# A change to a kernel

A Trainium2 kernel in raw Bass. Each change is traced through the code before it is run; then its result is given, and at the end why.

## The inputs

From the reference program:

~~~python
D_MODEL = 1024
BATCH = 1
SEQ = 512
DEPTH = 2
CHUNK = 64
Q_BLOCK = 128
EPS = 1e-6
D_PLE = 256
D_FF = 2816
A_HEADS = 8
A_KV_HEADS = 2
A_HEAD_DIM = 64
A_WINDOW = 128
A_WINDOW_CHUNKS = A_WINDOW // CHUNK
S5_CH = 256
S5_GROUP = 16
S5_GROUPS = S5_CH // S5_GROUP
S5_STATE = 64
C_HEADS = 8
C_HEAD_DIM = 64
C_Q_RANK = 256
C_KV_RANK = 128
IDX_HEADS = 4
IDX_DIM = 64
TOPK_MAX = 256
D_HEADS = 4
D_HEAD_DIM = 64
EV_WIDTHS = (A_HEADS * A_HEAD_DIM, A_KV_HEADS * A_HEAD_DIM, A_KV_HEADS * A_HEAD_DIM, S5_CH)
EV_IN = A_HEADS * A_HEAD_DIM + 2 * A_KV_HEADS * A_HEAD_DIM + S5_CH
EV_OUT = A_HEADS * A_HEAD_DIM + S5_CH
OD_WIDTHS = (C_Q_RANK, C_KV_RANK, IDX_DIM, IDX_HEADS,
             2 * D_HEADS * D_HEAD_DIM, 2 * D_HEADS * D_HEAD_DIM, 2 * D_HEADS * D_HEAD_DIM)
OD_IN = C_Q_RANK + C_KV_RANK + IDX_DIM + IDX_HEADS + 6 * D_HEADS * D_HEAD_DIM
OD_OUT = C_HEADS * C_HEAD_DIM + 2 * D_HEADS * D_HEAD_DIM
kernel_name = 'hybrid_streaming_encoder'
~~~

The reference program's inputs, by name, type and shape:

~~~text
x: float32 [1, 512, 1024]
p: float32 [2, 1, 512, 256]
norms: float32 [2, 4, 1024]
ffn_w_gate: float32 [2, 2, 1024, 2816]
ffn_w_up: float32 [2, 2, 1024, 2816]
ffn_w_down: float32 [2, 2, 2816, 1024]
ple_w_gate: float32 [2, 1024, 1024]
ple_w_proj: float32 [2, 256, 1024]
ev_w_in: float32 [1, 1024, 1024]
ev_w_out: float32 [1, 768, 1024]
a_sinks: float32 [1, 8]
s5_lam_re: float32 [1, 16, 64]
s5_lam_im: float32 [1, 16, 64]
s5_log_dt: float32 [1, 16]
s5_b_re: float32 [1, 16, 64, 16]
s5_b_im: float32 [1, 16, 64, 16]
s5_c_re: float32 [1, 16, 16, 64]
s5_c_im: float32 [1, 16, 16, 64]
s5_d: float32 [1, 16, 16]
s5_w_glu: float32 [1, 256, 256]
od_w_in: float32 [1, 1024, 1988]
od_w_out: float32 [1, 1024, 1024]
c_q_norm: float32 [1, 256]
c_kv_norm: float32 [1, 128]
c_w_uq: float32 [1, 256, 512]
c_w_uk: float32 [1, 128, 8, 64]
c_w_uv: float32 [1, 128, 8, 64]
c_w_qidx: float32 [1, 256, 256]
d_lam_q1: float32 [1, 64]
d_lam_k1: float32 [1, 64]
d_lam_q2: float32 [1, 64]
d_lam_k2: float32 [1, 64]
d_head_norm: float32 [1, 128]
final_norm: float32 [1024]
~~~

## The kernel

This version passes the check below. Parts that the changes do not touch are left out, as marked.

~~~python
from contextlib import ExitStack
import math
import concourse.bass as bass
from concourse import mybir
F32 = mybir.dt.float32
F32R = mybir.dt.float32r
I32 = mybir.dt.int32
ACT = mybir.ActivationFunctionType
ALU = mybir.AluOpType
AX_X = mybir.AxisListType.X
MULT, ADD, SUB = ALU.mult, ALU.add, ALU.subtract
P = 128
D = 1024
T = 512
FF = 2816
KD = D // P
NF = FF // P
# ... lines 18 to 21 left out
GROUP = 4
# ... lines 23 to 35 left out
S5_J = S5_G // 2
S5_L = 8
# ... lines 38 to 46 stand in the diff
PLE_ORDER = ("P0", "G0", "G1", "G2", "G3", "G4", "P1", "G5", "G6", "G7")
LENGTHS = (FFN_UP + FFN_DOWN, EV_IN, EV_OUT, FFN_UP + FFN_DOWN, len(PLE_ORDER),
           FFN_UP + FFN_DOWN, OD_IN, OD_OUT, FFN_UP + FFN_DOWN, len(PLE_ORDER))
STARTS = tuple(sum(LENGTHS[:i]) for i in range(len(LENGTHS) + 1))
# ... lines 51 to 72 left out
STEPS = ROUNDS + 2
# ... lines 74 to 94 left out
def encoder(nc, A, out):
    with ExitStack() as ctx:
# ... lines 97 to 99 left out
        def sem(name):
            return ctx.enter_context(nc.semaphore(name))
# ... lines 102 to 111 left out
        square, at_square = sb("square", [P, 2, T])
        std, at_std = sb("std", [P, T])
        sumsq, at_sumsq = sb("sumsq", [P, T])
        rstd, _ = sb("rstd", [P, T])
        ident, _ = sb("ident", [P, P])
        ones, _ = sb("ones", [P, P])
# ... lines 118 to 223 left out
        first_sq = over("first_sq", [P, KD, T], free_lo)
# ... lines 225 to 230 left out
        chunk_used = sem("chunk_used")
# ... lines 232 to 235 left out
        const_ready = sem("const_ready")
        h_ready = sem("h_ready")
        x_hi_ready = sem("x_hi_ready")
        x_lo_ready = sem("x_lo_ready")
# ... lines 240 to 246 stand in the diff
        p_loaded = sem("p_loaded")
        p_hi_ready = sem("p_hi_ready")
# ... lines 249 to 255 left out
        end = {n: sem(f"end_{n}") for n in ("square", "sums", "std", "rstd", "diag", "spread",
# ... lines 257 to 259 left out
        fast = {n: sem(f"fast_{n}") for n in (
            "x_gained", "x_normed", "x_sums", "x_hi", "x_ready", "w_sums", "t_hi",
            "t_ready", "product", "copied")}
# ... lines 263 to 291 left out
        def turn_of(first, j, i=0):
            return i + (first + j) // SLOTS
        def split_hi(act, first, j, i=0):
            if isinstance(i, int) and first + 4 * i + j >= CHUNKS:
                return
            slot = slot_of(first, j)
            act.wait_ge(raw_loaded[slot], turn_of(first, j, i) * 16 + 16)
            if not isinstance(i, int) or first + 4 * i + j >= SLOTS:
                act.wait_ge(chunk_used, i * 4 + (first + j - SLOTS + 1))
            act.activation(w_hi[:, slot], raw[:, slot], ACT.Copy).then_inc(hi_ready, 1)
        def split_lo(dve, first, j, i=0):
            if isinstance(i, int) and first + 4 * i + j >= CHUNKS:
                return
            slot = slot_of(first, j)
            dve.wait_ge(hi_ready, i * 4 + (first + j + 1))
# ... lines 307 to 313 stand in the diff
            t4 = t2 + 1 + b % 2
            return {"own": slice(turn, turn + 2), "B11": turn, "B21": turn + 1,
                    "T13": slice((turn + 2), (turn + 4)), "T1": turn + 2, "T3": turn + 3,
                    "T24": slice(t2, t4 + 1, t4 - t2), "T2": t2, "T4": t4,
# ... lines 318 to 320 left out
        def quarter(a, o):
            rows = slice(0, KH) if o == 4 else slice(KH, KD)
# ... lines 323 to 325 left out
        def tiles_before(n, k):
            return KD * (n - 1) + k + 1
# ... lines 328 to 334 stand in the diff
                dve.wait_ge(h_loaded[k // 2], 16)
            dve.scalar_tensor_tensor(out=x_lo[:, k], in0=h[:, k], scalar=gains[:, n, k:k + 1],
                                     in1=x_hi[:, k].bitcast(F32), op0=MULT, op1=SUB)\
               .then_inc(x_lo_ready, 1)
        def reciprocal_root(dve, n):
            dve.wait_ge(std_ready, n + 1)
            dve.reciprocal(rstd[:], std[:]).then_inc(rstd_ready, 1)
            dve.wait_ge(rstd_ready, n + 1)
        def act_low(dve, f, t):
            dve.wait_ge(ffn_sems["act_hi_ready"], t + 1 + NF * f)
            span = slice(t * T, (t + 1) * T)
            dve.tensor_tensor(act_lo[:, span], act_f[:, span], act_hi[:, span].bitcast(F32), SUB)\
               .then_inc(ffn_sems["act_ready"], 1)
        def tiles_split(j):
# ... lines 349 to 354 stand in the diff
                   .then_inc(s["gate_scaled"], 1)
            def up(t):
                dve.wait_ge(chunk_used, first + 2 * t + 2)
                dve.tensor_tensor(t2[:, t % 2], ps[:, PLAIN_BANKS[t][1]], rstd[:], MULT)\
                   .then_inc(s["up_scaled"], 1)
            def plain_product(t):
                dve.wait_ge(s["up_scaled"], t + 1 + NF * f)
                dve.wait_ge(s["silu_done"], t + 1 + NF * f)
                dve.tensor_tensor(act_f[:, t * T:(t + 1) * T], t2[:, t % 2], t1[:, t % 2], MULT)\
                   .then_inc(s["prod_done"], 1)
            def normalised(pair):
                rows = slice(2 * pair, 2 * pair + 2)
                dve.wait_ge(fast["x_gained"], KD * f + 2 * pair + 2)
                dve.tensor_tensor(xn[:, rows], xn[:, rows],
                                  rstd[:].unsqueeze(1).to_broadcast([P, 2, T]), MULT)\
                   .then_inc(fast["x_normed"], 1)
            def weight_sums(i, b):
# ... lines 372 to 378 left out
                dve.wait_ge(fast["w_sums"], counted(3, f, i, b, 1))
                dve.tensor_tensor(w_sum[:, 2], w_sum[:, 0], own[:, 3], ADD)\
                   .then_inc(fast["w_sums"], 1)
                dve.wait_ge(fast["w_sums"], counted(3, f, i, b, 2))
                dve.tensor_tensor(w_sum[:, 3], w_sum[:, 2], own[:, 1], ADD)\
                   .then_inc(fast["w_sums"], 1)
# ... lines 385 to 392 stand in the diff
                slot = slot_of(first, 2 * b)
                at = halves_of(first, b)[("own", "B22")[which]]
                src = raw_half[:, 2 * slot:2 * slot + 2] if which == 0 else raw_half[:, 2 * slot + 3]
                dve.wait_ge(hi_ready, i * 4 + (first + 2 * b + which + 1))
                dve.tensor_tensor(wf_lo[:, at], src, wf_hi[:, at].bitcast(F32), SUB)\
                   .then_inc(split_ready, 1)
            def gate_left(i, b):
                dve.wait_ge(fast["product"], counted(5, f, i, b, 4))
                dve.wait_ge(fast["copied"], counted(4, f, i, b, 1))
                dve.tensor_tensor(t1[:, b % 2, 0:HALF], ps[:, banks_of(b)[1], 0:HALF],
                                  part_sum[:, 0, HALF:], ADD).then_inc(s["gate_scaled"], 1)
            def up_right(i, b):
                dve.wait_ge(fast["copied"], counted(4, f, i, b, 4))
                dve.tensor_tensor(t2[:, b % 2, HALF:], part_sum[:, 3, HALF:], part_sum[:, 1, HALF:],
                                  ADD)
            def up_left(i, b):
                dve.wait_ge(chunk_used, i * 4 + (first + 2 * b + 1))
                dve.tensor_tensor(t2[:, b % 2, 0:HALF], ps[:, banks_of(b)[2], 0:HALF],
                                  part_sum[:, 2, HALF:], ADD).then_inc(s["up_scaled"], 1)
            def product(i, b):
                dve.wait_ge(s["up_scaled"], i * 2 + (b + 1) + NF * f)
                dve.wait_ge(s["silu_done"], i * 2 + (b + 1) + NF * f)
                dve.scalar_tensor_tensor(out=act_f[:, bass.ds((i * 2 + b) * T, T)],
                                         in0=t2[:, b % 2], scalar=-1.0, in1=t1[:, b % 2],
                                         op0=MULT, op1=MULT).then_inc(s["prod_done"], 1)
            def residual_sums():
                done = 4 * f
# ... lines 420 to 426 left out
                dve.wait_ge(fast["x_sums"], done + 1)
# ... lines 428 to 430 left out
                dve.wait_ge(fast["x_sums"], done + 3)
# ... lines 432 to 434 left out
            def residual_lo(o):
                dve.wait_ge(fast["x_hi"], 7 * f + o + 1)
                if o < 4:
                    dst, src, hi = xs_lo[:, o], x_sum[:, o], xs_hi[:, o]
                elif o == 4:
                    dst, src, hi = corner_lo[:], quarter(xn, o), corner_hi[:]
# ... lines 441 to 522 stand in the diff
                if d < GROUP - 1:
                    dve.wait_ge(tile_done, 3 * (2 * q + group) + d + 1)
                else:
                    dve.wait_ge(chunk_used, first + steps * (group + 1))
# ... lines 527 to 555 left out
        def ple_dve(dve, layer, n, first, last=False):
# ... lines 557 to 571 left out
            for j, what in enumerate(PLE_ORDER):
                if what != "G1":
                    split_lo(dve, first, AHEAD + j)
                if what[0] == "G":
# ... lines 576 to 582 left out
                    dve.wait_ge(chunk_used, first + j + 1)
                    if k >= GROUP:
                        dve.wait_ge(chunk_used, first + PLE_ORDER.index("P1") + 1)
# ... lines 586 to 599 left out
        def scale_tile(dve, n, first, j, bank, dsts):
            dve.wait_ge(chunk_used, first + j + 1)
# ... lines 602 to 881 left out
        def od_dve(dve):
# ... lines 883 to 941 left out
            def select(count):
                for number in range(chosen[1], min(chosen[1] + count, STEPS * len(CHOOSING))):
                    chosen[1] += 1
                    b, at = divmod(number, STEPS)
# ... lines 946 to 969 left out
            def mask(u):
# ... lines 971 to 977 left out
                if u >= 3:
                    dve.wait_ge(od_s["turned"], u - 2)
# ... lines 980 to 1028 left out
            def add_part(t):
# ... lines 1030 to 1032 left out
                else:
                    dve.wait_ge(chunk_used, STARTS[7] + 2 * group + 2)
# ... lines 1035 to 1037 left out
            def update(k):
# ... lines 1039 to 1042 left out
                else:
                    dve.wait_ge(chunk_used, STARTS[7] + 4 + 2 * group + 2)
# ... lines 1045 to 1104 left out
            for k in range(KD):
# ... lines 1106 to 1110 left out
                if k == GROUP + 1:
                    split_lo(dve, first, OD_IN + 9)
            gained_lo(dve, 6, KD - 1)
        @block.vector
        def _(dve):
            dve.wait_ge(gains_loaded, 16)
            for k in range(KD):
                gained_lo(dve, 0, k)
# ... lines 1119 to 1124 stand in the diff
            ev_in_dve(dve, 1, STARTS[1])
            ev_dve(dve)
            down_dve(dve, 2, STARTS[2], EV_OUT // 2, 1, 1.0, split=2)
            ffn_up_dve(dve, 1, 2, STARTS[3])
            down_dve(dve, 3, STARTS[3] + FFN_UP, NF // 2, 2, 0.5, lambda v: embedding_lo(v, 0), f=1)
# ... lines 1130 to 1149 left out
        def _(sp):
# ... lines 1151 to 1209 left out
            sp.wait_ge(end["out"], POOL_OUT)
            sp.dma_start(rows[:, 0:POOL_OUT], result[:, 0:POOL_OUT]).then_inc(stored, 16)
# ... lines 1212 to 1225 stand in the diff
                pool.wait_ge(h_ready, tiles_before(n, k))
                if k == 0:
                    pool.wait_ge(ssq_ready, n)
# ... lines 1229 to 1238 stand in the diff
            for dst, name in ((b_re, "s5_b_re"), (b_im, "s5_b_im"), (c0_re, "s5_c_re"),
                              (c0_im, "s5_c_im")):
                pool.dma_start(dst[:], A[name]).then_inc(tab_in, 16)
        def placed_zero(pool):
            pool.wait_ge(chunk_used, STARTS[0] + FFN_UP + NF // 2 + 6)
            pool.memset(placed[:], 0.0).then_inc(tab_zero, 1)
        def ev_pool(pool):
# ... lines 1246 to 1249 left out
            for m in range(NQ):
                if m == 2:
                    pool.wait_ge(chunk_used, STARTS[2])
# ... lines 1253 to 1257 left out
        def load_embedding(pool, layer, segment):
            pool.wait_ge(chunk_used, STARTS[segment + 1] - NF // 2 + 3)
            pool.dma_start(p_raw[:], A["pT"][layer].rearrange("(k p) t -> p k t", p=P))\
                .then_inc(p_loaded, 16)
        def od_pool(pool):
            pool.wait_ge(chunk_used, STARTS[6])
# ... lines 1264 to 1299 left out
        def _(pool):
            pool.memset(eps[:], EPS).then_inc(const_ready, 1)
            pool.memset(ones[:], 1.0).then_inc(const_ready, 1)
            pool.memset(minus[:], -1.0).then_inc(const_ready, 1)
            pool.memset(ident[:], 0.0).then_inc(const_ready, 1)
            pool.wait_ge(const_ready, 4)
# ... lines 1306 to 1312 stand in the diff
            ev_pool(pool)
            sum_squares(pool, 2)
            load_embedding(pool, 0, 3)
            sum_squares(pool, 3)
            sum_squares(pool, 4)
            sum_squares(pool, 5)
# ... lines 1319 to 1323 left out
            for k in range(POOL_OUT):
                pool.tensor_scalar(result[:, k], h[:, k], gains[:, 8, k:k + 1], None, MULT)\
                    .then_inc(end["gained"], 1)
            pool.wait_ge(end["copied"], 1)
            pool.wait_ge(end["gained"], POOL_OUT)
# ... lines 1329 to 1331 left out
        def root(act, n):
            act.wait_ge(ssq_ready, n + 1)
            act.activation(std[:], ps[:, 3 if n in (3, 7) else 4], ACT.Sqrt, bias=eps[:, 0:1],
                           scale=1.0 / D).then_inc(std_ready, 1)
# ... lines 1336 to 1342 left out
        def act_high(act, f, t, first=None):
            span = slice(t * T, (t + 1) * T)
            act.wait_ge(ffn_sems["prod_done"], t + 1 + NF * f)
            if t >= 2:
# ... lines 1347 to 1354 stand in the diff
            def gained(ks):
                if n == 0:
                    act.wait_ge(sum_step, KD - 1)
                for k in ks:
                    act.activation(xn[:, k], h[:, k], ACT.Copy, scale=gains[:, n, k:k + 1])\
                       .then_inc(fast["x_gained"], 1)
            def own_hi(i, b, which):
                slot = slot_of(first, 2 * b)
# ... lines 1363 to 1370 stand in the diff
                    act.wait_ge(chunk_used, i * 4 + (first + 2 * b - 1))
                act.activation(wf_hi[:, at], src, ACT.Copy).then_inc(hi_ready, 1)
# ... lines 1373 to 1380 stand in the diff
                act.activation(wf_hi[:, at], src, ACT.Copy).then_inc(fast["t_hi"], 1)
            def copy_part(i, b, which):
                bank = banks_of(b)[(0, 2, 0, 0)[which]]
                act.wait_ge(fast["product"], counted(5, f, i, b, (1, 2, 3, 5)[which]))
                act.wait_ge(s["up_scaled" if which else "gate_scaled"], i * 2 + b + NF * f)
                act.activation(part_sum[:, which, HALF:], ps[:, bank, 0:HALF],
                               ACT.Copy).then_inc(fast["copied"], 1)
            def silu_left(i, b):
                act.wait_ge(s["gate_scaled"], i * 2 + (b + 1) + NF * f)
                act.activation(t1[:, b % 2, 0:HALF], t1[:, b % 2, 0:HALF], ACT.Silu)
            def silu_right(i, b):
                act.wait_ge(chunk_used, i * 4 + (first + 2 * b + 2))
                act.wait_ge(s["prod_done"], i * 2 + (b - 1) + NF * f)
                act.activation(t1[:, b % 2, HALF:], ps[:, banks_of(b)[0], 0:HALF], ACT.Silu)\
                   .then_inc(s["silu_done"], 1)
            def residual_hi(o):
                if o < 4:
                    act.wait_ge(fast["x_sums"], 4 * f + (1, 3, 3, 4)[o])
                    dst, src = xs_hi[:, o], x_sum[:, o]
                else:
                    if o == 4:
# ... lines 1402 to 1477 stand in the diff
                if f is not None:
                    for t in tiles_split(j):
                        act_high(act, f, t, first)
                if j in early:
                    early[j](act)
            for j in range(steps):
                split_hi(act, first, AHEAD + steps + j)
                if j < GROUP and n < NORMS - 1:
                    gained_hi(act, n, j)
                if after and j == at:
                    after(act)
            if then:
                then(act)
# ... lines 1491 to 1496 stand in the diff
        def ple_act(act, layer, n, first, last=False):
            for j, what in enumerate(PLE_ORDER):
                if what != "G1":
                    split_hi(act, first, AHEAD + j)
# ... lines 1501 to 1518 left out
            if n + 1 < NORMS - 1:
                act.wait_ge(chunk_used, first + len(PLE_ORDER))
# ... lines 1521 to 1552 left out
        def exps(act, i):
            act.wait_ge(ev["bias"], i + 1)
            if i >= 2:
                act.wait_ge(ev["turned"], 2 * (i - 1))
# ... lines 1557 to 1563 left out
        def turned(act, i):
            if i == 0:
                act.wait_ge(tab_moved, 16 * S5_L)
            for kv in range(2):
                act.wait_ge(ev["turned"], 2 * i + kv + 1)
# ... lines 1569 to 1574 left out
        def ev_act(act):
# ... lines 1576 to 1588 left out
            def gate(t):
                act.wait_ge(s5["glu_done"], t + 1)
                if t == 0:
                    act.wait_ge(y_moved, 32)
                act.activation(glu[:, t], ps[:, t], ACT.Sigmoid).then_inc(s5["gate_ready"], 1)
# ... lines 1594 to 1600 left out
        def od_act(act):
# ... lines 1602 to 1623 left out
            def turned(u):
# ... lines 1625 to 1627 left out
                if u < D_UNITS:
                    act.wait_ge(od_s["turned"], u + 1)
# ... lines 1630 to 1636 left out
                act.wait_ge(od_s["turned"], u + 1)
                pair = slice(2 * (u % 2), 2 * (u % 2) + 2)
# ... lines 1639 to 1719 left out
            split_hi(act, first, OD_IN + 4)
            split_hi(act, first, OD_IN + 5)
            c_high(NQ - 1)
            split_hi(act, first, OD_IN + 6)
# ... lines 1724 to 1729 stand in the diff
        @block.scalar
        def _(act):
# ... lines 1732 to 1735 left out
            act.wait_ge(const_ready, 1)
# ... lines 1737 to 1739 left out
            split_hi(act, 0, 0)
# ... lines 1741 to 1747 stand in the diff
            ffn_up_act(act, 0, 0, STARTS[0], split=False)
# ... lines 1749 to 1751 left out
            down_act(act, 1, STARTS[0] + FFN_UP, NF // 2, early={1: angles},
# ... lines 1753 to 1766 left out
            for half in range(2):
                cols = slice(half * T // 2, (half + 1) * T // 2)
                act.wait_ge(h_ready, tiles_before(8, KD - 1) + half)
                act.activation(std[:, cols], h[:, KD - 1, cols], ACT.Square)\
                   .then_inc(end["square"], 1)
# ... lines 1772 to 1776 left out
        def in_chunk(pe, first, j, bank, i=0, n=None, rhs=(x_hi, x_lo), between=None, freed=None,
# ... lines 1778 to 1783 left out
            if n:
                pe.wait_ge(h_ready, tiles_before(n, GROUP))
# ... lines 1786 to 1797 left out
            if rows[-1] == KD - 1:
                last.then_inc(chunk_used, 1)
        def down_chunk(pe, first, j, group, start, stop_, rhs_hi, rhs_lo, i=0, whole=True,
# ... lines 1801 to 1803 left out
            for d in range(GROUP):
                if d in inside:
                    inside[d](pe)
                for row in range(2):
                    b = row * GROUP + d
# ... lines 1809 to 1812 left out
                if stop_ and d < GROUP - 1 and whole:
                    last.then_inc(tile_done, 1)
            last.then_inc(chunk_used, 1)
        def squares(pe, n):
            pe.wait_ge(sum_step, sums_before(n + 1))
            pe.matmul(ps[:, 3 if n in (3, 7) else 4], ones[:], sumsq[:], start=True, stop=True)\
              .then_inc(ssq_ready, 1)
# ... lines 1820 to 1836 stand in the diff
                    cols = slice(k * P, (k + 1) * P)
                    for part, (w, x) in enumerate(((wf_hi, hi), (wf_hi, lo), (wf_lo, hi))):
                        last = pe.matmul(ps[:, bank, 0:HALF], w[:, at, cols], x[:, k],
                                         start=(start and k == 0 and part == 0),
                                         stop=(stop and k == KH - 1 and part == 2),
                                         skip_group_check=True)
                last.then_inc(done, 1)
            def fast_tile(i, b):
                first_bank, left_bank, right_bank = banks_of(b)
# ... lines 1846 to 1875 stand in the diff
            for group in range(2):
# ... lines 1877 to 1892 left out
                if steps > 8:
                    with pe.Fori(0, 2, 1) as i:
                        for j in range(4):
                            at = i * 4 + (1 + j)
# ... lines 1897 to 1906 left out
        def ffn_pe(pe, f, n, first, between={}):
            ffn_up_pe(pe, f, n, first)
            pe.wait_ge(std_ready, n + 1)
            def ready(pe, m):
                pe.wait_ge(ffn_sems["act_ready"], m * 2 + 2 + NF * f)
            down_pe(pe, first + FFN_UP, NF // 2, ready, between)
        def ple_pe(pe, layer, n, first):
            for j, what in enumerate(PLE_ORDER):
                k = int(what[1])
                if what[0] == "P":
                    if k == 0:
                        pe.wait_ge(p_ready, layer + 1)
                        pe.wait_ge(h_ready, tiles_before(n, GROUP - 1))
                    else:
                        pe.wait_ge(ple_term, KD * layer + GROUP)
# ... lines 1922 to 1930 left out
                    last.then_inc(chunk_used, 1)
# ... lines 1932 to 1934 left out
                if k >= GROUP:
                    pe.wait_ge(ple_scaled, KD * layer + k - GROUP + 1)
# ... lines 1937 to 1950 left out
        def s5_turn_pe(pe):
            pe.wait_ge(tab, TAB["inputs"])
            pe.wait_ge(h_ready, tiles_before(1, GROUP - 1))
# ... lines 1954 to 2014 left out
        def turn(pe, i):
# ... lines 2016 to 2022 left out
            for kv in range(2):
# ... lines 2024 to 2026 left out
                last.then_inc(ev["turned"], 1)
# ... lines 2028 to 2040 left out
        def y_part(pe, c, state, last):
            pe.wait_ge(s5["state_ready"], 2)
            for g in range(S5_G):
                j, rows = g // 2, slice(S5_N * (g % 2), S5_N * (g % 2) + S5_N)
                done = pe.matmul(ps[:, 6 + g % 2, j * S5_C:(j + 1) * S5_C],
# ... lines 2046 to 2048 left out
            if last:
                done.then_inc(s5["y_done"], 1)
# ... lines 2051 to 2070 left out
        def od_pe(pe):
# ... lines 2072 to 2087 left out
            def index(b):
# ... lines 2089 to 2138 left out
            def turn(u):
# ... lines 2140 to 2156 left out
                last.then_inc(od_s["turned"], 1)
# ... lines 2158 to 2224 left out
            def out_tile(place, row0, d, bank, done):
                for m in range(2):
# ... lines 2227 to 2234 left out
                    if d == GROUP - 1:
                        last.then_inc(chunk_used, 1)
                if d < GROUP - 1:
                    last.then_inc(done, 1)
# ... lines 2239 to 2288 left out
        def _(pe):
# ... lines 2290 to 2315 left out
            pe.wait_ge(sum_step, sums_before(9) - 2)
# ... lines 2317 to 2343 left out
def layout(np, x):
    g = {k: np.asarray(v) for k, v in x.items()}
    def ffn(i, j):
        gate, up = (_out_tiles(np, g[n][i, j]) for n in ("ffn_w_gate", "ffn_w_up"))
        both = np.stack([gate, up], 1).reshape(-1, P, BLOCKS, P)
        return [both, _row_pairs(np, g["ffn_w_down"][i, j])]
    def ple(i):
        gate = _out_tiles(np, g["ple_w_gate"][i])
# ... lines 2352 to 2404 left out
~~~

## The check

Each version is built for the chip and then run in the instruction-level simulator with its race detector on. The run must end, and the outputs must be finite and agree with the reference within bounds. A version can fail by a data race, a semaphore race, a deadlock, NaN or inf, wrong values, a read of memory that it has not written, or a refusal by the build. The simulator fills memory that was never written with NaN and refuses most reads of bytes that still belong to an earlier tile.

## Change 1, to the kernel above

~~~diff
--- before.py
+++ after.py
@@ -38,9 +38,10 @@
 S5_C = T // S5_L
 S5_T = 2
 FFN_UP, FFN_DOWN = 2 * NF, NF
-PLAIN = 6
+PLAINS = (6, 4, 4, 4)
 PLAIN_BANKS = ((0, 1), (2, 3), (5, 6), (0, 1), (2, 3), (0, 1))
-FAST = NF - PLAIN
+SQUARED = (2, 6)
+FAST_BEFORE = tuple(sum(NF - p for p in PLAINS[:f]) for f in range(4))
 HALF = T // 2
 KH = KD // 2
 EV_IN, EV_OUT, OD_IN, OD_OUT = 8, 6, 16, 8
@@ -240,7 +241,7 @@
         sum_step = sem("sum_step")
         ssq_ready = sem("ssq_ready")
         std_ready = sem("std_ready")
-        first_squared = sem("first_squared")
+        squared = sem("squared")
         rstd_ready = sem("rstd_ready")
         tile_done = sem("tile_done")
         z_ready = sem("z_ready")
@@ -307,7 +308,7 @@
             dve.tensor_tensor(w_lo[:, slot], raw[:, slot], w_hi[:, slot].bitcast(F32), SUB)\
                .then_inc(split_ready, 1)
         def counted(each, f, i, b, n):
-            return i * (2 * each) + (each * (b - PLAIN + FAST * f) + n)
+            return i * (2 * each) + (each * (b - PLAINS[f] + FAST_BEFORE[f]) + n)
         def halves_of(first, b):
             turn = 2 * (first % SLOTS)
             t2 = (turn + 4) % (2 * SLOTS)
@@ -328,7 +329,9 @@
         AFTER = 8
         POOL_OUT = 2
         def sums_before(n):
-            return 0 if n == 0 else KD - 1 + (2 * KD - 1) * (n - 1)
+            return sum(KD - 1 if m == 0 else 2 * KD - 1 - GROUP * (m in SQUARED) for m in range(n))
+        def squares_before(n):
+            return KD + GROUP * SQUARED.index(n)
         def gained_lo(dve, n, k):
             dve.wait_ge(x_hi_ready, KD * n + k + 1)
             if n == 0:
@@ -349,6 +352,8 @@
             return range(2 if j == 0 else 4 + 2 * j, min(6 + 2 * j, NF))
         def ffn_up_dve(dve, f, n, first):
             s = ffn_sems
+            plain = PLAINS[f]
+            pair = plain // 2
             def gate(t):
                 dve.wait_ge(chunk_used, first + 2 * t + 1)
                 dve.tensor_tensor(t1[:, t % 2], ps[:, PLAIN_BANKS[t][0]], rstd[:], MULT)\
@@ -385,8 +390,8 @@
             def sums_lo(i, b, which):
                 at = halves_of(first, b)[("T24", "T13")[which]]
                 src = w_sum[:, 2:4] if which == 0 else w_sum[:, 0:2]
-                opening = isinstance(i, int) and 2 * i + b == PLAIN
-                dve.wait_ge(fast["t_hi"], counted(2, f, i, b, 2 - which if opening else 1 + which))
+                turned = isinstance(i, int) and 2 * i + b < plain + 2
+                dve.wait_ge(fast["t_hi"], counted(2, f, i, b, 2 - which if turned else 1 + which))
                 dve.tensor_tensor(wf_lo[:, at], src, wf_hi[:, at].bitcast(F32), SUB)\
                    .then_inc(fast["t_ready"], 1)
             def own_lo(i, b, which):
@@ -441,82 +446,136 @@
                 else:
                     dst, src, hi = (quarter(a, o) for a in (x_lo, xn, x_hi))
                 dve.tensor_tensor(dst, src, hi.bitcast(F32), SUB).then_inc(fast["x_ready"], 1)
-            def fast_tile(i, b, more=True, down=False):
-                if more:
-                    weight_sums(i, b + 1)
-                    sums_lo(i, b + 1, 0)
+            def opening_tile():
+                weight_sums(pair, 1)
+                gate_left(pair, 0)
+                own_lo(pair, 1, 0)
+                sums_lo(pair, 1, 1)
+                up_right(pair, 0)
+                sums_lo(pair, 1, 0)
+                own_lo(pair, 1, 1)
+                up_left(pair, 0)
+                product(pair, 0)
+            def fast_tile(i, b):
+                weight_sums(i, b + 1)
+                sums_lo(i, b + 1, 0)
                 gate_left(i, b)
-                if more:
-                    own_lo(i, b + 1, 0)
-                if down:
-                    split_lo(dve, first, FFN_UP)
+                own_lo(i, b + 1, 0)
                 up_right(i, b)
-                if more:
-                    sums_lo(i, b + 1, 1)
-                    own_lo(i, b + 1, 1)
-                if down:
-                    split_lo(dve, first, FFN_UP + 1)
-                    for t in range(2):
-                        act_low(dve, f, t)
+                sums_lo(i, b + 1, 1)
+                own_lo(i, b + 1, 1)
                 up_left(i, b)
                 product(i, b)
-            split_lo(dve, first, 2)
-            split_lo(dve, first, 3)
-            if n != 4:
+            def last_tile(i, b):
+                act_low(dve, f, 0)
+                act_low(dve, f, 1)
+                gate_left(i, b)
+                split_lo(dve, first, FFN_UP)
+                up_right(i, b)
+                split_lo(dve, first, FFN_UP + 1)
+                up_left(i, b)
+                product(i, b)
+            def passage_of_six():
+                split_lo(dve, first, 2)
+                split_lo(dve, first, 3)
+                if n != 4:
+                    split_lo(dve, first, 4)
+                if n == 0:
+                    split_lo(dve, first, 5)
+                reciprocal_root(dve, n)
+                gate(0)
+                up(0)
+                normalised(0)
+                normalised(1)
+                if n == 4:
+                    split_lo(dve, first, 4)
+                if n:
+                    split_lo(dve, first, 5)
+                plain_product(0)
+                normalised(2)
+                normalised(3)
+                gate(1)
+                up(1)
+                split_lo(dve, first, 6)
+                plain_product(1)
+                split_lo(dve, first, 7)
+                residual_sums()
+                gate(2)
+                up(2)
+                residual_lo(0)
+                residual_lo(1)
+                plain_product(2)
+                split_lo(dve, first, 8)
+                residual_lo(2)
+                residual_lo(3)
+                split_lo(dve, first, 9)
+                residual_lo(4)
+                gate(3)
+                up(3)
+                split_lo(dve, first, 10)
+                plain_product(3)
+                weight_sums(3, 0)
+                split_lo(dve, first, 11)
+                own_lo(3, 0, 0)
+                gate(4)
+                up(4)
+                sums_lo(3, 0, 1)
+                plain_product(4)
+                gate(5)
+                sums_lo(3, 0, 0)
+                up(5)
+                residual_lo(5)
+                plain_product(5)
+                own_lo(3, 0, 1)
+                residual_lo(6)
+            def passage_of_four():
+                split_lo(dve, first, 2)
+                split_lo(dve, first, 3)
+                reciprocal_root(dve, n)
+                gate(0)
+                up(0)
+                normalised(0)
+                normalised(1)
+                plain_product(0)
+                normalised(2)
+                normalised(3)
                 split_lo(dve, first, 4)
-            if n == 0:
+                residual_sums()
                 split_lo(dve, first, 5)
-            reciprocal_root(dve, n)
-            gate(0)
-            up(0)
-            normalised(0)
-            normalised(1)
-            if n == 4:
-                split_lo(dve, first, 4)
-            if n:
-                split_lo(dve, first, 5)
-            plain_product(0)
-            normalised(2)
-            normalised(3)
-            gate(1)
-            up(1)
-            split_lo(dve, first, 6)
-            plain_product(1)
-            split_lo(dve, first, 7)
-            residual_sums()
-            gate(2)
-            up(2)
-            residual_lo(0)
-            residual_lo(1)
-            plain_product(2)
-            split_lo(dve, first, 8)
-            residual_lo(2)
-            residual_lo(3)
-            split_lo(dve, first, 9)
-            residual_lo(4)
-            gate(3)
-            up(3)
-            split_lo(dve, first, 10)
-            plain_product(3)
-            weight_sums(3, 0)
-            split_lo(dve, first, 11)
-            own_lo(3, 0, 0)
-            gate(4)
-            up(4)
-            sums_lo(3, 0, 1)
-            plain_product(4)
-            gate(5)
-            sums_lo(3, 0, 0)
-            up(5)
-            residual_lo(5)
-            plain_product(5)
-            own_lo(3, 0, 1)
-            residual_lo(6)
-            with dve.Fori(PLAIN // 2, NF // 2 - 1, 1) as i:
+                gate(1)
+                up(1)
+                residual_lo(0)
+                residual_lo(1)
+                plain_product(1)
+                split_lo(dve, first, 6)
+                weight_sums(2, 0)
+                residual_lo(2)
+                residual_lo(3)
+                split_lo(dve, first, 7)
+                residual_lo(4)
+                own_lo(2, 0, 0)
+                gate(2)
+                up(2)
+                sums_lo(2, 0, 1)
+                plain_product(2)
+                gate(3)
+                sums_lo(2, 0, 0)
+                up(3)
+                residual_lo(5)
+                plain_product(3)
+                own_lo(2, 0, 1)
+                residual_lo(6)
+            if plain == 6:
+                passage_of_six()
+            else:
+                passage_of_four()
+            opening_tile()
+            fast_tile(pair, 1)
+            with dve.Fori(pair + 1, NF // 2 - 1, 1) as i:
                 fast_tile(i, 0)
                 fast_tile(i, 1)
             fast_tile(NF // 2 - 1, 0)
-            fast_tile(NF // 2 - 1, 1, more=False, down=True)
+            last_tile(NF // 2 - 1, 1)
         def down_dve(dve, n, first, steps, q, scale, after=None, early={}, beside=(), split=0, f=None):
             def update(k):
                 group, d = divmod(k, GROUP)
@@ -1119,6 +1178,12 @@
                 if k == 0:
                     split_lo(dve, 0, 0)
             split_lo(dve, 0, 1)
+            for k in range(1, KD):
+                dve.wait_ge(squared, k + 1)
+                if k > 1:
+                    dve.wait_ge(sum_step, k - 1)
+                dve.tensor_tensor(sumsq[:], first_sq[:, 0] if k == 1 else sumsq[:],
+                                  first_sq[:, k], ADD).then_inc(sum_step, 1)
             ffn_up_dve(dve, 0, 0, STARTS[0])
             down_dve(dve, 1, STARTS[0] + FFN_UP, NF // 2, 0, 0.5,
                      early=S5_EARLY, beside=S5_BESIDE, f=0)
@@ -1212,14 +1277,6 @@
             sp.wait_ge(stored, 16 * KD // 2)
         def sum_squares(pool, n, between=None):
             done = sums_before(n)
-            if n == 0:
-                for k in range(1, KD):
-                    pool.wait_ge(first_squared, k + 1)
-                    if k > 1:
-                        pool.wait_ge(sum_step, k - 1)
-                    pool.tensor_tensor(sumsq[:], first_sq[:, 0] if k == 1 else sumsq[:],
-                                       first_sq[:, k], ADD).then_inc(sum_step, 1)
-                return
             for k in range(KD - 1 if n == NORMS - 1 else KD):
                 if between and k == GROUP:
                     between(pool)
@@ -1229,10 +1286,15 @@
                     pool.tensor_tensor(sumsq[:], h[:, 0], h[:, 0], MULT).then_inc(sum_step, 1)
                     done += 1
                     continue
-                pool.tensor_tensor(square[:, k % 2], h[:, k], h[:, k], MULT).then_inc(sum_step, 1)
-                pool.wait_ge(sum_step, done + 1)
+                if n in SQUARED and k >= GROUP:
+                    pool.wait_ge(squared, squares_before(n) + k - GROUP + 1)
+                else:
+                    pool.tensor_tensor(square[:, k % 2], h[:, k], h[:, k], MULT)\
+                        .then_inc(sum_step, 1)
+                    done += 1
+                    pool.wait_ge(sum_step, done)
                 pool.tensor_tensor(sumsq[:], sumsq[:], square[:, k % 2], ADD).then_inc(sum_step, 1)
-                done += 2
+                done += 1
                 pool.wait_ge(sum_step, done)
         def s5_loads(pool):
             pool.wait_ge(chunk_used, STARTS[0] + FFN_UP)
@@ -1306,7 +1368,6 @@
             pool.affine_select(out=ident[:], in_=ident[:], compare_op=ALU.not_equal, fill=1.0,
                                base=0, pattern=[[-1, P]], channel_multiplier=1)\
                 .then_inc(const_ready, 1)
-            sum_squares(pool, 0)
             s5_loads(pool)
             sum_squares(pool, 1, placed_zero)
             pool.wait_ge(chunk_used, STARTS[1])
@@ -1347,8 +1408,13 @@
                 act.wait_ge(chunk_used, first - 1)
             act.activation(act_hi[:, span], act_f[:, span], ACT.Copy)\
                .then_inc(ffn_sems["act_hi_ready"], 1)
+        def tile_squared(act, n, k):
+            act.wait_ge(sum_step, sums_before(n) + min(2 * k - 3, k + 2))
+            act.activation(square[:, k % 2], h[:, k], ACT.Square).then_inc(squared, 1)
         def ffn_up_act(act, f, n, first, split=True):
             s = ffn_sems
+            plain = PLAINS[f]
+            pair = plain // 2
             def silu(tile):
                 act.wait_ge(s["gate_scaled"], tile + 1 + NF * f)
                 act.activation(t1[:, tile % 2], t1[:, tile % 2], ACT.Silu).then_inc(s["silu_done"], 1)
@@ -1363,8 +1429,8 @@
                 at = halves_of(first, b)[("own", "B22")[which]]
                 src = raw_half[:, 2 * slot:2 * slot + 2] if which == 0 else raw_half[:, 2 * slot + 3]
                 act.wait_ge(raw_loaded[slot + which], turn_of(first, 2 * b + which, i) * 16 + 16)
-                if isinstance(i, int) and 2 * i + b == PLAIN:
-                    act.wait_ge(chunk_used, first + 2 * PLAIN - (3, 0)[which])
+                if isinstance(i, int) and 2 * i + b == plain:
+                    act.wait_ge(chunk_used, first + 2 * plain - (3, 0)[which])
                 elif which == 0:
                     act.wait_ge(fast["product"], counted(5, f, i, b - 1, 4))
                 else:
@@ -1373,8 +1439,8 @@
             def sums_hi(i, b, which):
                 at = halves_of(first, b)[("T24", "T13")[which]]
                 src = w_sum[:, 2:4] if which == 0 else w_sum[:, 0:2]
-                if isinstance(i, int) and 2 * i + b == PLAIN:
-                    act.wait_ge(chunk_used, first + 2 * PLAIN - (1, 2)[which])
+                if isinstance(i, int) and 2 * i + b == plain:
+                    act.wait_ge(chunk_used, first + 2 * plain - (1, 2)[which])
                 else:
                     act.wait_ge(fast["product"], counted(5, f, i, b - 1, (3, 5)[which]))
                 act.wait_ge(fast["w_sums"], counted(3, f, i, b, (3, 1)[which]))
@@ -1402,76 +1468,121 @@
                         act.wait_ge(fast["x_normed"], 4 * f + 4)
                         dst = corner_hi[:]
                     else:
-                        act.wait_ge(chunk_used, first + 2 * PLAIN)
+                        act.wait_ge(chunk_used, first + 2 * plain)
                         dst = quarter(x_hi, o)
                     src = quarter(xn, o)
                 act.activation(dst, src, ACT.Copy).then_inc(fast["x_hi"], 1)
-            def fast_tile(i, b, more=True, down=False):
+            def opening_tile():
+                copy_part(pair, 0, 0)
+                copy_part(pair, 0, 1)
+                copy_part(pair, 0, 2)
+                own_hi(pair, 1, 0)
+                copy_part(pair, 0, 3)
+                sums_hi(pair, 1, 1)
+                silu_left(pair, 0)
+                sums_hi(pair, 1, 0)
+                own_hi(pair, 1, 1)
+                silu_right(pair, 0)
+            def fast_tile(i, b):
                 copy_part(i, b, 0)
                 copy_part(i, b, 1)
                 copy_part(i, b, 2)
-                if more:
-                    sums_hi(i, b + 1, 0)
-                    own_hi(i, b + 1, 0)
-                if down:
-                    act.wait_ge(fast["product"], counted(5, f, i, b, 4))
-                    split_hi(act, first, FFN_UP)
+                sums_hi(i, b + 1, 0)
+                own_hi(i, b + 1, 0)
                 copy_part(i, b, 3)
-                if more:
-                    sums_hi(i, b + 1, 1)
-                if down:
-                    split_hi(act, first, FFN_UP + 1)
-                    for t in range(2):
-                        act_high(act, f, t)
+                sums_hi(i, b + 1, 1)
                 silu_left(i, b)
-                if more:
-                    own_hi(i, b + 1, 1)
+                own_hi(i, b + 1, 1)
                 silu_right(i, b)
-            if split:
+            def last_tile(i, b):
+                act_high(act, f, 0)
+                act_high(act, f, 1)
+                copy_part(i, b, 0)
+                copy_part(i, b, 1)
+                copy_part(i, b, 2)
+                act.wait_ge(fast["product"], counted(5, f, i, b, 4))
+                split_hi(act, first, FFN_UP)
+                copy_part(i, b, 3)
+                split_hi(act, first, FFN_UP + 1)
+                silu_left(i, b)
+                silu_right(i, b)
+            def passage_of_six():
+                if split:
+                    split_hi(act, first, 2)
+                    split_hi(act, first, 3)
+                if n == 4:
+                    root(act, n)
+                    gained(range(KH))
+                    split_hi(act, first, 4)
+                    gained(range(KH, KD))
+                elif n:
+                    root(act, n)
+                    split_hi(act, first, 4)
+                    gained(range(KD))
+                else:
+                    split_hi(act, first, 4)
+                    split_hi(act, first, 5)
+                    root(act, n)
+                    gained(range(KD))
+                silu(0)
+                if n:
+                    split_hi(act, first, 5)
+                split_hi(act, first, 6)
+                silu(1)
+                split_hi(act, first, 7)
+                for o in range(4):
+                    residual_hi(o)
+                silu(2)
+                split_hi(act, first, 8)
+                split_hi(act, first, 9)
+                residual_hi(4)
+                silu(3)
+                split_hi(act, first, 10)
+                split_hi(act, first, 11)
+                own_hi(3, 0, 0)
+                silu(4)
+                sums_hi(3, 0, 1)
+                silu(5)
+                sums_hi(3, 0, 0)
+                residual_hi(5)
+                own_hi(3, 0, 1)
+                residual_hi(6)
+            def passage_of_four():
                 split_hi(act, first, 2)
                 split_hi(act, first, 3)
-            if n == 4:
+                if n == 4:
+                    gained(range(2))
                 root(act, n)
-                gained(range(KH))
+                gained(range(2 if n == 4 else 0, KH))
                 split_hi(act, first, 4)
                 gained(range(KH, KD))
-            elif n:
-                split_hi(act, first, 4)
-                gained(range(KD))
-                root(act, n)
+                silu(0)
+                split_hi(act, first, 5)
+                for o in range(4):
+                    residual_hi(o)
+                silu(1)
+                split_hi(act, first, 6)
+                residual_hi(4)
+                split_hi(act, first, 7)
+                own_hi(2, 0, 0)
+                silu(2)
+                sums_hi(2, 0, 1)
+                silu(3)
+                sums_hi(2, 0, 0)
+                residual_hi(5)
+                own_hi(2, 0, 1)
+                residual_hi(6)
+            if plain == 6:
+                passage_of_six()
             else:
-                split_hi(act, first, 4)
-                split_hi(act, first, 5)
-                root(act, n)
-                gained(range(KD))
-            silu(0)
-            if n:
-                split_hi(act, first, 5)
-            split_hi(act, first, 6)
-            silu(1)
-            split_hi(act, first, 7)
-            for o in range(4):
-                residual_hi(o)
-            silu(2)
-            split_hi(act, first, 8)
-            split_hi(act, first, 9)
-            residual_hi(4)
-            silu(3)
-            split_hi(act, first, 10)
-            split_hi(act, first, 11)
-            own_hi(3, 0, 0)
-            silu(4)
-            sums_hi(3, 0, 1)
-            silu(5)
-            sums_hi(3, 0, 0)
-            residual_hi(5)
-            own_hi(3, 0, 1)
-            residual_hi(6)
-            with act.Fori(PLAIN // 2, NF // 2 - 1, 1) as i:
+                passage_of_four()
+            opening_tile()
+            fast_tile(pair, 1)
+            with act.Fori(pair + 1, NF // 2 - 1, 1) as i:
                 fast_tile(i, 0)
                 fast_tile(i, 1)
             fast_tile(NF // 2 - 1, 0)
-            fast_tile(NF // 2 - 1, 1, more=False, down=True)
+            last_tile(NF // 2 - 1, 1)
         def down_act(act, n, first, steps, after=None, at=AFTER, split=0, early={}, then=None, f=None):
             for j in range(split, steps):
                 split_hi(act, first, AHEAD + j)
@@ -1491,6 +1602,8 @@
             if n < NORMS - 1:
                 for k in range(min(steps, GROUP), KD):
                     gained_hi(act, n, k)
+                    if n in SQUARED and k >= GROUP:
+                        tile_squared(act, n, k)
         def embedding_hi(act, layer):
             act.wait_ge(p_loaded, 16 * (layer + 1))
             act.activation(p_hi[:], p_raw[:], ACT.Copy).then_inc(p_hi_ready, 1)
@@ -1724,6 +1837,8 @@
             split_hi(act, first, OD_IN + 7)
             for k in range(KD):
                 gained_hi(act, 6, k)
+                if k >= GROUP:
+                    tile_squared(act, 6, k)
                 if k == GROUP:
                     split_hi(act, first, OD_IN + 8)
                     split_hi(act, first, OD_IN + 9)
@@ -1741,7 +1856,7 @@
             for k in range(1, KD):
                 gained_hi(act, 0, k)
             for k in range(KD):
-                act.activation(first_sq[:, k], h[:, k], ACT.Square).then_inc(first_squared, 1)
+                act.activation(first_sq[:, k], h[:, k], ACT.Square).then_inc(squared, 1)
                 if k in (0, 3, 7):
                     split_hi(act, STARTS[0], 1 + k // 3)
             act.wait_ge(const_ready, 5)
@@ -1820,17 +1935,19 @@
         def ffn_up_pe(pe, f, n, first):
             s = ffn_sems
             if n == 4:
-                for rows in (range(KD - 1), range(KD - 1, KD)):
-                    for j in range(2):
-                        in_chunk(pe, first, j, j, n=n, rows=rows)
+                for j in range(2):
+                    in_chunk(pe, first, j, j, n=n, rows=range(KD - 1))
                 squares(pe, n)
-            for j in range(2 if n == 4 else 0, 2 * PLAIN):
+                for j in range(2):
+                    in_chunk(pe, first, j, j, n=n, rows=range(KD - 1, KD))
+            plain = PLAINS[f]
+            for j in range(2 if n == 4 else 0, 2 * plain):
                 t, half = divmod(j, 2)
                 before = [e for e in range(t) if PLAIN_BANKS[e] == PLAIN_BANKS[t]]
                 if before:
                     pe.wait_ge(s[("gate_scaled", "up_scaled")[half]], before[-1] + 1 + NF * f)
                 in_chunk(pe, first, j, PLAIN_BANKS[t][half], n=n if j == 0 else None)
-                if j == (1 if n else 2):
+                if j == (0 if n in SQUARED else 1):
                     squares(pe, n)
             def product(bank, at, hi, lo, start, stop, done):
                 for k in range(KH):
@@ -1846,30 +1963,35 @@
                 at = halves_of(first, b)
                 def mixed(o):
                     return xs_hi[:, o], xs_lo[:, o]
-                def plain(o):
+                def unmixed(o):
                     if o == 4:
                         return corner_hi, corner_lo
                     return quarter(x_hi, o), quarter(x_lo, o)
                 pe.wait_ge(split_ready, i * 4 + (first + 2 * b + 1))
                 pe.wait_ge(fast["x_ready"], 7 * f + 5)
                 pe.wait_ge(s["silu_done"], i * 2 + (b - 1) + NF * f)
-                product(first_bank, at["B11"], *plain(4), True, False, fast["product"])
-                pe.wait_ge(fast["t_ready"], counted(2, f, i, b, 2))
+                product(first_bank, at["B11"], *unmixed(4), True, False, fast["product"])
+                turned = isinstance(i, int) and 2 * i + b < plain + 2
+                pe.wait_ge(fast["t_ready"], counted(2, f, i, b, 1 if turned else 2))
                 pe.wait_ge(s["up_scaled"], i * 2 + (b - 1) + NF * f)
                 product(right_bank, at["T1"], *mixed(0), True, False, fast["product"])
+                if turned:
+                    pe.wait_ge(fast["t_ready"], counted(2, f, i, b, 2))
                 pe.wait_ge(fast["copied"], counted(4, f, i, b, 1))
                 product(first_bank, at["T2"], *mixed(1), False, False, fast["product"])
                 pe.wait_ge(fast["x_ready"], 7 * f + 6)
                 pe.wait_ge(s["gate_scaled"], i * 2 + (b - 1) + NF * f)
-                product(left_bank, at["B21"], *plain(5), True, True, fast["product"])
+                product(left_bank, at["B21"], *unmixed(5), True, True, fast["product"])
                 pe.wait_ge(fast["copied"], counted(4, f, i, b, 3))
                 product(first_bank, at["T3"], *mixed(2), False, False, fast["product"])
                 pe.wait_ge(split_ready, i * 4 + (first + 2 * b + 2))
                 product(right_bank, at["B22"], *mixed(3), False, True, chunk_used)
                 pe.wait_ge(fast["x_ready"], 7 * f + 7)
                 pe.wait_ge(fast["copied"], counted(4, f, i, b, 4))
-                product(first_bank, at["T4"], *plain(6), False, True, chunk_used)
-            with pe.Fori(PLAIN // 2, NF // 2, 1) as i:
+                product(first_bank, at["T4"], *unmixed(6), False, True, chunk_used)
+            fast_tile(plain // 2, 0)
+            fast_tile(plain // 2, 1)
+            with pe.Fori(plain // 2 + 1, NF // 2, 1) as i:
                 fast_tile(i, 0)
                 fast_tile(i, 1)
         def down_pe(pe, first, steps, ready, between={}, tiles=None, inside={}):
~~~

### Trace

**1. Hunks in order.**
- Constants: `PLAINS`, `SQUARED`, `FAST_BEFORE` replace `PLAIN`, `FAST`. Semaphore `first_squared` becomes `squared`.
- `counted`, `sums_before` and `squares_before` change the counts.
- DVE: `turned` order in `sums_lo`; `opening_tile`, `fast_tile`, `last_tile`; passages of six and of four. The first `sumsq` sum moves from Pool to DVE.
- Pool: for n=2 and 6, rows 4 to 7 only add; ACT squares them (`tile_squared`).
- ACT: matching passages, and `act_high` 0 and 1 at the head of the last tile.
- PE: position of `squares`, `t_ready` split in two, first fast pair unrolled.

**2. Counts.** NF=22, so `FAST_BEFORE` = 0, 16, 34, 52. For f=1, i=2, b=0, `counted(5,…,1)` = 20+5·(0−4+16)+1 = 81, and 16 earlier tiles × 5 products + 1 = 81. `sums_before` gives 0, 7, 22, 33, 48, 63, 78, 89, 104. For n=2 Pool makes 1 + 3·2 + 4·1 = 11 increments, and 33−22 = 11. `squares_before` is 8 for n=2 and 12 for n=6, matching 8 first squares and then 4. The counts agree.

**3. First norm on DVE.** k=1 waits `squared` ≥ 2 and reads `first_sq` 0 and 1; k=2 waits `sum_step` ≥ 1 before rereading `sumsq`. That wait is needed, since the Trainium skill says the DRAIN does not make a same-engine read-after-write safe. Does xn overwrite `first_sq` early? `gained` for n=0 waits `sum_step` ≥ 7. Does Pool's n=1 increment mix in? Its k=0 waits `ssq_ready` ≥ 1, which follows the seventh DVE increment. DVE reaches these sums after `split_lo(dve, 0, 1)`, which needs `hi_ready` 2, given by ACT after square 0. No cycle.

**4. ACT squares.** The waits are base + min(2k−3, k+2): k=4→5, 5→7, 6→8, 7→9. Pool's adds end at 3 (k=1), 5 (k=2), 7 (k=3), 8 (k=4), 9 (k=5). So k=4 takes `square[:,0]` after add 2, k=5 takes slot 1 after add 3, k=6 after add 4, k=7 after add 5. For n=2 Pool's add waits `squared` 9 to 12. `h[:, k]` is covered by `gained_hi(act, n, k)` just before; its body is left out. Every k the waits depend on is lower than the k ACT is squaring, so nothing closes a ring.

**5. PE `squares`.** n=0 after chunk 1: ACT `split_hi` 4 and 5 need `chunk_used` 1 and 2, both given by then. n=2, 6 after chunk 0: ACT runs `root` before `split_hi` 4, which PE needs only at chunk 4. n=4: bank 4 is written while banks 0 and 1 hold open groups; different banks, so the zero region does not touch them. The later loop starts at j=2, so `squares` is not repeated.

**6. Passage of four, slots.** 2·plain is 8 or 12, both multiples of four, so tile `plain` starts in the same slot. ACT waits first+5 (own), +6 (T13), +7 (T24), +8 (B22), one per finished chunk 4 to 7. `weight_sums(2, 0)` needs raw chunks 8 and 9, which replace 4 and 5; `split_lo` 4 and 5 come before it.

**7. Passage of four, cycles.** DVE `own_lo(2,0,0)` waits ACT `own_hi`, which needs `chunk_used` first+5; PE's chunk 4 needs only split 4. `silu(2)` follows `gate(2)`, `sums_hi(…,1)` needs first+6, `silu(3)` needs `gate(3)` at first+7, `sums_hi(…,0)` needs first+7, `up(3)` and `residual_hi(5)` need first+8. PE's chunks 6 and 7 wait for gate 0 and up 0, and for splits 6 and 7, all earlier. It runs through.

**8. PSUM reuse.** Tile 4 follows t2 in (5,6) and t3 in (0,1). Its waits are `silu_done`, `up_scaled` and `gate_scaled` ≥ 3, so t2 is read except possibly an up bank used as the first bank. `banks_of` is left out. Before, tile 6 likewise ran with t5 in (0,1) unread, so its first bank needed to avoid those two. For tile 5 the waits are ≥ 4, and its `own_lo` follows `up(3)` on DVE. Nothing printed shows a conflict.

**9. Opening tile.** `turned` holds for tiles plain and plain+1. DVE waits `t_hi` 1 for T13 and 2 for T24; ACT issues `sums_hi(…,1)` and then 0 in both; PE waits `t_ready` 1 before T1 and 2 before T2. Tile plain+2 is called with b=2 from `fast_tile(pair, 1)`: 2·pair+2 < plain+2 is false, and the order is T24 first there. Overwrites in wf_hi: own waits product 4, T13 product 5, T24 product 3 (T4 alternates between two halves), B22 the B22 increment. `silu_left` needs `gate_scaled`, given by `gate_left` ahead of DVE's wait for `sums_lo(…,0)`. Copy 3 needs T3, T3 needs copied 3. No ring.

**10. Loops.** DVE and ACT: pair/0, pair/1, then i=pair+1…9, then 10/0 and 10/1. PE: pair, then i=pair+1…10. All reach tiles plain…21. `last_tile` keeps the product-4 wait before `split_hi(FFN_UP)`, and copy 3 (product 5) before the next split.

**11. `act_high` moved forward.** It writes `act_hi` spans 0 and 1 before the last tile's products rather than after product 5. `prod_done` 1 and 2 are long met. Could those bytes lie over something the last tile still reads? The `chunk_used first - 1` wait is given only for t ≥ 2, suggesting that spans 0 and 1 are not over operands; the placement itself is left out. This remains open.

**12. n=4 early `gained(range(2))`.** It now writes xn before `root`. Does a PLE temporary live there? `ple_act` waits `chunk_used` for all ten chunks for the next norm, so PE is done. Its remaining lines are left out, so DVE's last use is not visible.

**13. Names.** `plain` is now an integer in PE and the helper is `unmixed`; both calls were renamed. Pool's `s5_loads` still waits `chunk_used` itself, so losing `sum_squares(0)` removes no order.

**14. Weighing.** No printed line yields a fault. The riskiest new access is ACT writing `square[:, k % 2]`, closed by `min(2 * k - 3, k + 2)`. The residue is a possible data race on hidden overlays from steps 8, 11 and 12. The forecast is a pass.

Verdict before the run: it passes the check (chance of passing: 71 in 100).

### Result

The version failed with a data race.

~~~text
RaceCondition: Single-core race (core 0)
READ(ones) without proper synchronization with prior op WRITE(ones) which is Pool instruction #6, but this READ is only synchronized with Pool instructions through #5.
Prior Instruction I-3688 :  PL Memset out=[dt.float32@ones_set:[[128, 128], [1, 128]]] mode=Const constant=1065353216  update:S[const_ready]++1
Current Instruction I-6755 :  PE Matmult wait:S[sum_step]>=7 out=[dt.float32@ps_set+2048:[[4096, 128], [1, 512]]] in=[dt.float32@sumsq_set:[[512, 128], [1, 512]], dt.float32@ones_set:[[128, 128], [1, 128]]] start_tensor_calc=True stop_tensor_calc=True tile_size=(128, 128) tile_position=(0, 0)  update:S[ssq_ready]++1
~~~

## Trying a fix

The PE matmul of `squares` for n=0 waits `sum_step` >= 7 and reads `ones`, whose memset is Pool instruction #6; PE is ordered only after Pool through #5, likely the `eps` memset seen through ACT's `const_ready` >= 1. Before the change Pool made those seven increments in `sum_squares(pool, 0)`, after its constants, so the wait carried the memset with it. Moving the sums to DVE cut that path; step 13 wrongly saw no order lost. ACT's wait for 5 comes after its squares, so they do not carry it. PE needs its own wait. `const_ready` gets four memset increments and one from `affine_select`, hence 5. Placed in `squares` for n=0, it covers later `ones` reads and orders `ident` and `minus` for PE too.

~~~diff
--- before.py
+++ after.py
@@ -1930,4 +1930,6 @@
             last.then_inc(chunk_used, 1)
         def squares(pe, n):
+            if n == 0:
+                pe.wait_ge(const_ready, 5)
             pe.wait_ge(sum_step, sums_before(n + 1))
             pe.matmul(ps[:, 3 if n in (3, 7) else 4], ones[:], sumsq[:], start=True, stop=True)\
~~~

All five constant increments then precede PE's first read of `ones`, while the sums stay on DVE. Pool makes them at the head of its block, with only a wait on its own memsets, so no ring closes, and 5 is the final count, so no later increment can race. The remaining risk is a second fault hidden until now: the early `act_high` and `act_low` of the last tile, or `gained(range(2))` for n=4, over left-out overlays. A pass is likelier than not. Chance of passing: 70 in 100.

The patched version passed the check.

The run confirms the cure: the missing order of `ones` is supplied and the sums stay on DVE; the patched version was not run on a chip. The wait also orders `ident` and `minus`, which this read does not need, and gives up no part of the change. The try's "PE needs its own wait" is too strong: a wait for the constants on DVE ahead of its adds, or on ACT ahead of its squares, would carry the memset to PE through `sum_step` as well. The forecast's "5 is the final count" holds for the printed lines only; that no left-out line raises `const_ready` further was a guess.

## Why change 1 failed

The rule, from the message and the code: a read of what another engine wrote needs a chain of waits back to the completed write. Before the change `pool.wait_ge(const_ready, 4)` stood ahead of Pool's seven adds and covered the memset of `ones`, so their `sum_step` increments carried it to PE. DVE's adds wait only on `squared` and `sum_step`.

On a chip the engines are unsynchronized, by the Trainium skill, so the hazard is real. The memset is early and would probably land first; a wrong result is not run.

The trace in hindsight. Step 13 went wrong: "Pool's `s5_loads` still waits `chunk_used` itself, so losing `sum_squares(0)` removes no order." It looked only at what follows on Pool, not at what Pool's increments had carried to PE. The printed lines pointed to it, though the start of the PE block is left out: `squares` reads `ones[:]` behind `pe.wait_ge(sum_step, sums_before(n + 1))` alone, and Pool sets `ones`. Step 3 checked the moved adds for `sumsq`, `first_sq` and the count of seven, but not the other operand of the matmul that waits on them. Step 5 checked the matmul's bank and place, not its inputs. Step 14's "No printed line yields a fault" rests on the same miss, and the hidden overlays that it doubted were not where the fault lay.

Step 6 says slots match because 8 and 12 are multiples of four; `SLOTS` is not printed, though `turn_of`, which adds one turn for every four chunks, implies 4. The counts in step 2 recount correctly: 81, 11, and 104 after eight norms. Step 13 also says "both calls were renamed", but there are three calls, `unmixed(4)`, `unmixed(5)` and `unmixed(6)`; all three were renamed. The worries of steps 8, 11 and 12 touch lines the repair leaves alone, and the patched version passed the check with them.

To carry over. When the instructions that raise a semaphore move to another engine, list every operand of the instructions that run behind a wait on it, and check that every earlier access that the old engine's increments had carried, constants included, is still ordered.
